# A change to a kernel

A Trainium2 kernel in Tile for eight cores. Each change is traced through the code before it is run; then its result is given, and at the end why.

## The inputs

From the reference program:

~~~python
D_MODEL = 2048
BATCH = 1
SEQ = 256
DEPTH = 1
CTX_LEN = 256
GRID_W = 64
N_BRANCH = 4
BRANCH_W = D_MODEL // N_BRANCH
GROUP_W = 128
N_GROUPS = BRANCH_W // GROUP_W
N_IN_SLICES = 8
IN_W = N_IN_SLICES * BRANCH_W
POOL_WINDOWS = (2, 4, 8, 16)
CHUNK = 128
CONV_W = 4
LRU_C = 8.0
NA_HEADS = N_GROUPS
NA_HEAD_DIM = GROUP_W
NA_WIN_R = 8
NA_WIN_C = 16
D_FF = -(-(8 * D_MODEL) // (3 * 256)) * 256
EPS = 1e-6
NEG_INF = -1e30
kernel_name = "hybrid_pool_sgu_rglru_natten_gated_merge"
_drawn_inputs = setup_float32
def setup_float32(seed: int = 0) -> dict:
    key = jax.random.key(0)
    ks = jax.random.split(key, 32)
    f32 = jnp.float32
    D = D_MODEL
    def nrm(k, shape, std):
        return jax.random.normal(k, shape, f32) * std
    a_c = jax.random.uniform(ks[21], (DEPTH, 2, BRANCH_W), f32, 0.9, 0.999)
    a_base = a_c ** (1.0 / LRU_C)
    return {
        "x": nrm(ks[0], (BATCH, SEQ, D), 1.0),
        "c": nrm(ks[1], (BATCH, D), 1.0),
        "ctx": nrm(ks[2], (BATCH, CTX_LEN, D), 1.0),
        "c_ctx": nrm(ks[3], (D,), 1.0),
        "w_mod": nrm(ks[4], (DEPTH, D, 6 * D), 0.5 * D ** -0.5),
        "b_mod": nrm(ks[5], (DEPTH, 6 * D), 0.02),
        "g_mix": 1.0 + nrm(ks[6], (DEPTH, D), 0.02),
        "g_ffn": 1.0 + nrm(ks[7], (DEPTH, D), 0.02),
        "g_final": 1.0 + nrm(ks[8], (D,), 0.02),
        "w_in": nrm(ks[9], (DEPTH, D, IN_W), D ** -0.5),
        "w_pool": nrm(ks[10], (DEPTH, N_GROUPS, GROUP_W, GROUP_W), GROUP_W ** -0.5),
        "pool_scale": 1.0 + nrm(ks[11], (DEPTH, BRANCH_W), 0.1),
        "gmlp_ln_g": 1.0 + nrm(ks[12], (DEPTH, BRANCH_W), 0.02),
        "w_sp": nrm(ks[13], (DEPTH, N_GROUPS, CHUNK, CHUNK), CHUNK ** -0.5),
        "b_sp": 1.0 + nrm(ks[14], (DEPTH, N_GROUPS, CHUNK), 0.1),
        "conv_w": nrm(ks[15], (DEPTH, CONV_W, BRANCH_W), CONV_W ** -0.5),
        "conv_b": nrm(ks[16], (DEPTH, BRANCH_W), 0.02),
        "w_rg": nrm(ks[17], (DEPTH, 2, N_GROUPS, GROUP_W, GROUP_W), GROUP_W ** -0.5),
        "b_rg": nrm(ks[18], (DEPTH, 2, BRANCH_W), 0.1),
        "w_ig": nrm(ks[19], (DEPTH, 2, N_GROUPS, GROUP_W, GROUP_W), GROUP_W ** -0.5),
        "b_ig": nrm(ks[20], (DEPTH, 2, BRANCH_W), 0.1),
        "lru_lam": jnp.log(a_base) - jnp.log1p(-a_base),
        "rpb": nrm(ks[22], (DEPTH, NA_HEADS, 2 * NA_WIN_R - 1, 2 * NA_WIN_C - 1), 0.1),
        "w_branch": nrm(ks[23], (DEPTH, N_BRANCH, BRANCH_W, D), BRANCH_W ** -0.5),
        "w_gate": nrm(ks[24], (DEPTH, D, N_BRANCH, D), D ** -0.5),
        "w_out": nrm(ks[25], (DEPTH, D, D), D ** -0.5),
        "w_ffn_gate": nrm(ks[26], (DEPTH, D, D_FF), D ** -0.5),
        "w_ffn_up": nrm(ks[27], (DEPTH, D, D_FF), D ** -0.5),
        "w_ffn_down": nrm(ks[28], (DEPTH, D_FF, D), D_FF ** -0.5),
    }
def setup_float32(seed=0):
    import zlib
    import numpy as np
    out = dict(_drawn_inputs(seed))
    spreads = {}
    factors = {'g_mix': 5.79,
     'g_ffn': 33.597,
     'g_final': 23.021,
     'pool_scale': 14.576,
     'gmlp_ln_g': 67.16,
     'b_sp': 14.015,
     'b_rg': 23.971,
     'b_ig': 20.673,
     'rpb': 200.0,
     'conv_b': 10.387}
    for name, (base, spread) in spreads.items():
        noise = np.random.default_rng([zlib.crc32(name.encode()), seed]).standard_normal(out[name].shape)
        drawn = base * np.exp(spread * noise) if base else spread * noise
        out[name] = __import__('jax').numpy.asarray(drawn.astype(out[name].dtype))
    for name, factor in factors.items():
        out[name] = (out[name] * factor).astype(out[name].dtype)
    return out
def setup_inputs():
    return {k: jnp.asarray(v).astype(jnp.bfloat16) for k, v in setup_float32(0).items()}
~~~

## The kernel

This version passes the check below. Parts that the changes do not touch are left out, as marked.

~~~python
from contextlib import ExitStack
from concourse import mybir
import concourse.bass as bass
AF = mybir.ActivationFunctionType
OP = mybir.AluOpType
BF = mybir.dt.bfloat16
F32 = mybir.dt.float32
ET = mybir.EngineType
AX = ("core_a", "core_b", "hbm")
GX = ("core_a", "core_b")
G8 = [list(range(8))]
EPS = 1e-6
NEG = -1e30
FB = 704
def input_shard_spec():
    return {
        "w_gate": (None, None, None, AX),
        "w_branch": (None, None, None, AX),
        "w_out": (None, None, AX),
        "w_ffn_gate": (None, None, AX),
        "w_ffn_up": (None, None, AX),
        "w_ffn_down": (None, None, AX),
# ... lines 23 to 36 left out
def kernel(tc, ins, outs):
    nc = tc.nc
    V, S, PE, PL, SP = nc.vector, nc.scalar, nc.tensor, nc.gpsimd, nc.sync
    es = ExitStack()
    with es:
        p1 = es.enter_context(tc.sbuf_pool(name="p1", bufs=1, reuse_waits="tile"))
        ring = es.enter_context(tc.sbuf_pool(name="ring", bufs=6))
        psp = es.enter_context(tc.psum_pool(name="psp", bufs=8))
        keep = late = fp = p1
        def bank(dt=F32):
            return psp.tile([128, 512] if dt == F32 else [128, 1024], dt, name="ps", tag="ps")
        hx = keep.tile([128, 8, 516], BF, name="hx")
        cx = keep.tile([128, 8, 512], BF, name="cx")
        m1g = keep.tile([128, 8, 4, 2], F32, name="m1g")
        m2g = keep.tile([128, 8, 4], F32, name="m2g")
        stg = keep.tile([128, 8, 4], F32, name="stg")
        ag = [keep.tile([128, 8, 6, 128], BF, name=f"ag{h}") for h in range(2)]
        rx, rc = ag[0][:, :, 0:2, :].rearrange("p r a b -> p r (a b)"), ag[0][:, :, 2:4, :].rearrange("p r a b -> p r (a b)")
# ... lines 55 to 58 left out
        shared = [hx, cx, m1g, m2g, stg, *ag]
        cc = es.enter_context(tc.collective(replica_groups=G8, sems=18, shared_outs=[t[:] for t in shared]))
        incs = {}
        def send(i, dst, src, a2a=False):
            pat = "R p S f -> S p R f" if a2a else "R p f -> S p R f"
            if len(dst.shape) == 4:
                dst = dst.rearrange("p r a b -> p r (a b)")
            kw = {"rearrange": pat} if a2a else {"repeat": pat}
            incs[i] = (cc.remote_dma_broadcast_einops(dst, src, remote_sem=cc.sems[i], **kw), dst)
        def wait(i):
            inc, dst = incs[i]
            cc.wait_inc(cc.sems[i], inc, acquire=[dst])
        pv = V.partition_id()
        pd = SP.partition_id()
        pa = S.partition_id()
        rows = lambda a: a.rearrange("(a b) -> a b", b=128)
        bmod = rows(ins["b_mod"][0])
        vr1 = keep.tile([48, 128], BF, name="vr1")
        S.dma_start(out=vr1[0:16, :], in_=rows(ins["c"][0]))
        S.dma_start(out=vr1[16:32, :], in_=rows(ins["c_ctx"][:]))
        S.dma_start(out=vr1[32:48, :], in_=rows(ins["g_mix"][0]))
        ident = keep.tile([128, 128], BF, name="ident")
        PL.memset(ident[:], 0.0)
        PL.affine_select(out=ident[:], in_=ident[:], compare_op=OP.not_equal, fill=1.0, base=0,
                         pattern=[[-1, 128]], channel_multiplier=1)
        epst = keep.tile([128, 1], F32, name="epst")
        V.memset(epst[:], EPS)
        ones = keep.tile([128, 128], BF, name="ones")
        V.memset(ones[:], 1.0)
        tab = keep.tile([128, 3, 8], F32, name="tab")
# ... lines 89 to 93 left out
        cv = keep.tile([128, 3, 1], F32, name="cv")
        V.tensor_copy(cv[:], tab[:, :, bass.ds(pv, 1)])
        hw, hh, fl = cv[:, 0, :], cv[:, 1, :], cv[:, 2, :]
        vr2 = keep.tile([26, 128], BF, name="vr2")
        vr4 = keep.tile([8, 128], BF, name="vr4")
        vr3 = keep.tile([4, 128], BF, name="vr3")
        VC1 = keep.tile([128, 48], F32, name="VC1")
        VC2 = keep.tile([128, 38], F32, name="VC2")
        tiny = keep.tile([128, 2], F32, name="tiny")
        scr = keep.tile([1, 128], BF, name="scr")
        with tc.manual_schedule(engines={ET.PE, ET.SP, ET.Pool, ET.DVE, ET.Activation}):
            nthr = [0]
            def hold(ap):
                i = nthr[0]
                nthr[0] += 1
                SP.dma_start(out=scr[0:1, i * 2:i * 2 + 2], in_=ap[0:1, 0:2])
            hist = []
            def load(out, in_, probe, depth=3):
                if len(hist) >= depth and len(hist) % 2 == 0:
                    hold(hist[-depth])
                SP.dma_start(out=out, in_=in_)
                hist.append(probe)
            xcn = ring.tile([128, 2, 2048], BF, name="rg", tag="rg")
# ... lines 117 to 121 left out
            for i in range(2):
                w = ring.tile([128, 8, 512], BF, name="rg", tag="rg")
# ... lines 124 to 130 left out
            T = st(1) * 1536 + st(2) * 512 + st(4) * 1536 + st(5) * 512 - st(7) * 1024
# ... lines 132 to 138 left out
            ss = keep.tile([64, 4], F32, name="ss")
            CUT = 1152
# ... lines 141 to 150 left out
            th32 = p1.tile([128, 32], F32, name="th32")
# ... lines 152 to 156 left out
            xs = p1.tile([128, 16, 32], BF, name="xs", tag="sel")
            cs_ = p1.tile([128, 16, 32], BF, name="cs_", tag="cs")
            V.tensor_copy(xs[:], pbv[:, :, 0, :])
            send(0, hx[:, :, 0:512], xs[:].rearrange("p a b -> p (a b)"))
            sc = keep.tile([128, 2, 16], BF, name="sc")
# ... lines 162 to 164 left out
            xo = p1.tile([128, 2, 256], BF, name="xo", tag="uq")
            SP.dma_start(out=xo[:], in_=ins["x"][0].rearrange("(t p) d -> p t d", p=128)[:, :, bass.ds(pd * 256, 256)])
            win_d = ins["w_in"][0].rearrange("(k p) c -> p k c", p=128)
            winw = [ring.tile([128, 8, 512], BF, name="rg", tag="rg") for _ in range(2)]
            def load_win(i, q):
                ks = slice(i * 8 + q * 4, i * 8 + q * 4 + 4)
                for c, off in ((0, offP), (256, offQ)):
                    SP.dma_start(out=winw[i][:, q * 4:q * 4 + 4, c:c + 256], in_=win_d[:, ks, bass.ds(off, 256)])
            load_win(0, 0)
            m1 = p1.tile([128, 4, 2], F32, name="m1")
            negI = p1.tile([128, 128], BF, name="negI")
# ... lines 176 to 179 left out
            D = p1.tile([128, 2, 128], F32, name="D", tag="D")
            PL.iota(D[:], pattern=[[128, 2], [-1, 128]], base=0, channel_multiplier=1,
                    allow_small_or_imprecise_dtypes=True)
            tt = p1.tile([128, 128], F32, name="tt", tag="tt")
            PL.iota(tt[:], pattern=[[1, 128]], base=0, channel_multiplier=0, allow_small_or_imprecise_dtypes=True)
            zc = p1.tile([128, 2, 260], BF, name="zc", tag="zc")
# ... lines 186 to 201 left out
            load_win(0, 1)
            load_win(1, 0)
            load_win(1, 1)
            wpool = p1.tile([128, 128], BF, name="wpool")
            wsp = p1.tile([128, 128], BF, name="wsp")
            wrg = p1.tile([128, 128], BF, name="wrg")
            wig = p1.tile([128, 128], BF, name="wig")
            bspb = p1.tile([128, 128], BF, name="bspb")
            biasT = p1.tile([128, 4, 64], BF, name="biasT")
            wgd = ins["w_gate"][0].rearrange("(k p) n c -> p k n c", p=128)
            def load256(view):
                w = ring.tile([128, 16, 256], BF, name="rg", tag="rg")
                for q in range(2):
                    load(w[:, q * 8:q * 8 + 8, :], view[:, q * 8:q * 8 + 8, :], w[0:1, q * 8, 0:16])
                return w
            gw = [load256(wgd[:, :, 0, :])]
            rpb = ins["rpb"]
            for rr in range(2):
                src = bass.AP(rpb, (pd & 1) * (-62) + (7 - rr) * 31 - 48, [[1, 64], [31, 4], [1, 64]])
                SP.dma_start(out=biasT[rr * 64:rr * 64 + 64], in_=src)
            for o_, i_ in ((wsp, ins["w_sp"][0, 0]), (wrg, ins["w_rg"][0, 0, 0]), (wig, ins["w_ig"][0, 0, 0])):
                SP.dma_start(out=o_[:], in_=i_)
            gw.append(load256(wgd[:, :, 1, :]))
            for o_, i_ in ((wpool, ins["w_pool"][0, 0]), (bspb, ins["b_sp"][0, 0].partition_broadcast(128))):
                SP.dma_start(out=o_[:], in_=i_)
            gw.append(load256(wgd[:, :, 2, :]))
            for i, a in ((0, bmod[bass.ds(pd * 4 + 48, 4), :]), (4, bmod[bass.ds(pd * 2 + 32, 2), :]), (6, bmod[bass.ds(pd * 2 + 80, 2), :])):
                SP.dma_start(out=vr4[i:i + a.shape[0], :], in_=a)
            gw.append(load256(wgd[:, :, 3, :]))
            wb = load256(ins["w_branch"][0].rearrange("n (k p) c -> p (n k) c", p=128))
            ssw = []
            for i in range(2):
                w = ring.tile([128, 8, 512], BF, name="rg", tag="rg")
                for q in range(2):
                    k0 = i * 8 + q * 4
                    load(w[:, q * 4:q * 4 + 4, :], wmod[:, k0:k0 + 4, bass.ds(pd * 512 + 6144, 512)], w[0:1, q * 4, 0:16])
                ssw.append(w)
            g1w = load256(wmod[:, :, bass.ds(pd * 256 + 4096, 256)])
            wo = load256(ins["w_out"][0].rearrange("(k p) c -> p k c", p=128))
            wf = p1.tile([128, 16, 2, FB], BF, name="wf")
            fgd = ins["w_ffn_gate"][0].rearrange("(k p) c -> p k c", p=128)
            fud = ins["w_ffn_up"][0].rearrange("(k p) c -> p k c", p=128)
            for c0, c1 in ((0, 384), (384, 704)):
                for u, d in enumerate((fgd, fud)):
                    for q in range(4):
                        load(wf[:, q * 4:q * 4 + 4, u, c0:c1], d[:, q * 4:q * 4 + 4, c0:c1], wf[0:1, q * 4, u, c0:c0 + 16])
            g2w = load256(wmod[:, :, bass.ds(pd * 256 + 10240, 256)])
            gfb = keep.tile([128, 256], BF, name="gfb")
            SP.dma_start(out=gfb[:], in_=ins["g_final"][bass.ds(pd * 256, 256)].partition_broadcast(128))
            wdt = [ring.tile([128, 16, 256], BF, name="rg", tag="rg") for _ in range(3)]
            wd5 = p1.tile([128, 4, 256], BF, name="wd5")
            fdd = ins["w_ffn_down"][0].rearrange("(r f) c -> r f c", f=FB)
            for r in range(8):
                i, o = divmod(r, 3)
                load(wdt[i][:, o * 5:o * 5 + 5, :], fdd[r, 0:640, :].rearrange("(j p) c -> p j c", p=128), wdt[i][0:1, o * 5, 0:16], 4)
            for e in range(2):
                SP.dma_start(out=wd5[e * 64:e * 64 + 64], in_=fdd[:, 640:704, :].rearrange("(r e) p c -> p r e c", e=2)[:, :, e, :])
            xoT = keep.tile([128, 2, 256], BF, name="xoT")
            pb = bank(BF)
            for cb in range(2):
                for t in range(2):
                    PE.transpose(pb[:, cb * 256 + t * 128:cb * 256 + t * 128 + 128], xo[:, t, cb * 128:cb * 128 + 128], ident[:])
            S.copy(xoT[:].rearrange("p a b -> p (a b)"), pb[:, 0:512])
            wait(0)
            wait(1)
            hT = p1.tile([128, 16, 256], BF, name="hT", tag="hT")
            cT = p1.tile([128, 16, 256], BF, name="cT", tag="cT")
            A1 = p1.tile([128, 2, 16], F32, name="A1")
# ... lines 270 to 272 left out
            for s, (src, dst) in enumerate(((hx, hT), (cx, cT))):
                if s == 1:
                    S.copy(cs_[:], pbv[:, :, 1, :])
                    send(2, cx[:], cs_[:].rearrange("p a b -> p (a b)"))
                    wait(2)
                for k in range(16):
# ... lines 279 to 285 left out
            hoff = p1.tile([128, 3], F32, name="hoff")
# ... lines 287 to 291 left out
            cnt = p1.tile([128, 128], F32, name="cnt", tag="cnt")
            rcn = p1.tile([128, 128], F32, name="rcn", tag="rcn")
            lo = p1.tile([128, 128], F32, name="lo", tag="lo")
# ... lines 295 to 298 left out
            bm = p1.tile([128, 2, 128], F32, name="bm", tag="bm")
            band = p1.tile([128, 2, 128], BF, name="band")
            be = p1.tile([128, 2, 128], F32, name="be", tag="be")
# ... lines 302 to 305 left out
            dg = p1.tile([128, 4, 128], BF, name="dg", tag="dg")
            for i in range(4):
                V.tensor_scalar(dg[:, i, :], ident[:], VC2[:, 24 + i:25 + i], None, op0=OP.mult)
            lk = p1.tile([128, 3], F32, name="lk")
# ... lines 310 to 313 left out
            px = [bank(), bank()]
# ... lines 315 to 318 left out
            for k in range(16):
                for t in range(2):
                    PE.matmul(pc[t][:, 0:256], cT[:, k, t * 128:t * 128 + 128], winw[k // 8][:, k % 8, 0:256], start=k == 0, stop=k == 15)
            sx = p1.tile([128, 2, 2, 2, 2, 128], BF, name="sx", tag="b4")
# ... lines 323 to 342 left out
            st6 = p1.tile([128, 2, 6], F32, name="st6")
            mv = p1.tile([128, 2, 2], F32, name="mv")
# ... lines 345 to 350 left out
            sq = p1.tile([128, 2, 2, 2, 2, 128], BF, name="sq", tag="c4")
# ... lines 352 to 356 left out
            gth = keep.tile([128, 2, 4, 256], BF, name="gth")
            gstate = [0, None]
            def fill(m):
                for _ in range(m):
                    i = gstate[0]
                    if i == 128:
                        return
                    n, cb, k = i // 32, i // 16 % 2, i % 16
                    if k == 0:
                        gstate[1] = bank()
                    PE.matmul(gstate[1][:, 0:256], gw[n][:, k, cb * 128:cb * 128 + 128], hT[:, k, :], start=k == 0, stop=k == 15)
                    if k == 15:
                        S.activation(gth[:, cb, n, :], gstate[1][:, 0:256], AF.Tanh, scale=0.5)
                    gstate[0] += 1
            wait(3)
            wait(15)
            wait(5)
            bit = lambda e: nc.s_assert_within(e, 0, 3, skip_runtime_bounds_check_because="three times one bit of pid")
# ... lines 375 to 379 left out
            sel = p1.tile([128, 3, 2, 128], BF, name="sel", tag="sel")
            hv = p1.tile([128, 3, 128], BF, name="hv")
            uq = p1.tile([128, 3, 256], BF, name="uq", tag="uq")
            cs = p1.tile([128, 3, 2, 128], BF, name="cs", tag="cs")
            stl = p1.tile([128, 2], F32, name="stl")
# ... lines 385 to 389 left out
            kT = p1.tile([128, 512], BF, name="kT", tag="kT")
            qT = p1.tile([128, 128], BF, name="qT")
            zv = p1.tile([128, 512], BF, name="zv", tag="zv")
            wspT = p1.tile([128, 128], BF, name="wspT")
            uT = p1.tile([128, 128], BF, name="uT")
            gl = p1.tile([128, 256], BF, name="gl")
            lg = p1.tile([128, 256], BF, name="lg")
            gq = p1.tile([128, 256], F32, name="gq")
            nmx = p1.tile([128, 3], F32, name="nmx")
            pr = p1.tile([128, 512], BF, name="pr", tag="pr")
            prT = p1.tile([128, 4, 128], BF, name="prT", tag="prT")
            ys = p1.tile([128, 640], BF, name="ys")
            sg = p1.tile([128, 128], F32, name="sg", tag="tt")
            po = p1.tile([128, 128], BF, name="po")
            lrA = p1.tile([128, 4, 512], F32, name="lrA", tag="cT")
            lrB = p1.tile([128, 4, 512], F32, name="lrB", tag="lrB")
            thr, thi, t2, aa = (lrA[:, i, :] for i in range(4))
            av, sqt, hf, hbk = (lrB[:, i, :] for i in range(4))
            X, C = slice(256, 512), slice(0, 256)
            def conv(s, w):
                for i in range(4):
                    PE.matmul(pz[:, w], dg[:, i, :], zc[:, s, i:i + 256], start=i == 0, stop=i == 3)
                S.activation(zv[:, w], pz[:, w], AF.Identity, bias=VC2[:, 28:29])
            def lru_gates(w):
                PE.matmul(pR[:, w], wrg[:], zv[:, w], start=True, stop=True)
                PE.matmul(pI[:, w], wig[:], zv[:, w], start=True, stop=True)
                S.activation(thr[:, w], pR[:, w], AF.Tanh, scale=0.5, bias=lk[:, 1:2])
                S.activation(av[:, w], thr[:, w], AF.Exp, scale=lk[:, 0:1], bias=lk[:, 0:1])
                S.activation(t2[:, w], thr[:, w], AF.Tanh, scale=lk[:, 0:1], bias=lk[:, 0:1])
                S.activation(thi[:, w], pI[:, w], AF.Tanh, scale=0.5, bias=lk[:, 2:3])
                V.tensor_tensor(aa[:, w], av[:, w], av[:, w], op=OP.mult)
                V.scalar_tensor_tensor(aa[:, w], aa[:, w], 1.0, t2[:, w], op0=OP.add, op1=OP.mult)
# ... lines 422 to 475 left out
            V.tensor_scalar(gl[:], gl[:], 0.5, None, op0=OP.mult)
# ... lines 477 to 485 left out
            V.tensor_tensor_scan(hf, av, thi, 0.0, op0=OP.mult, op1=OP.add)
            V.tensor_tensor_scan(hbk[:, 0:256][:, ::-1], av[:, 0:256][:, ::-1], thi[:, 0:256][:, ::-1], 0.0, op0=OP.mult, op1=OP.add)
            V.tensor_tensor_scan(hbk[:, 256:512][:, ::-1], av[:, 256:512][:, ::-1], thi[:, 256:512][:, ::-1], hbk[:, 0:1], op0=OP.mult, op1=OP.add)
            fill(8)
# ... lines 490 to 495 left out
            V.scalar_tensor_tensor(hf[:, X], hf[:, X], hoff[:, 2:3], gl[:], op0=OP.mult, op1=OP.mult)
            V.scalar_tensor_tensor(hbk[:, X], hbk[:, X], hh, gl[:], op0=OP.mult, op1=OP.mult)
            V.tensor_tensor(ys[:, 384:640], hf[:, X], hbk[:, X], op=OP.add)
            send(4, yg, ys[:])
            fill(128)
            lsum = p1.tile([128, 4, 256], BF, name="lsum")
            ygv = yg.rearrange("p (g d) f -> p g d f", d=2)
            def merge(h):
                pmm = [bank(), bank()]
                for n in (0, 1, 3, 2):
                    for cb in range(2):
                        for g in range(4):
                            mov = {0: yg[:, 2 * g + h, 256:384], 1: yg[:, 2 * g + h, 128:256],
                                   3: yg[:, 2 * g + h, 0:128], 2: lsum[:, g, h * 128:h * 128 + 128]}[n]
                            PE.matmul(pmm[cb][:, n * 128:n * 128 + 128], wb[:, n * 4 + g, cb * 128:cb * 128 + 128], mov,
                                      start=g == 0, stop=g == 3)
                prod = p1.tile([128, 2, 4, 128], F32, name="prod", tag="b4")
                md = p1.tile([128, 2, 128], BF, name="md", tag=f"md{h}")
                for cb in range(2):
                    V.scalar_tensor_tensor(prod[:, cb], gth[:, cb, :, h * 128:h * 128 + 128], 1.0,
                                           pmm[cb][:].rearrange("p (n t) -> p n t", n=4), op0=OP.add, op1=OP.mult)
                V.tensor_tensor(prod[:, :, 0:2], prod[:, :, 0:2], prod[:, :, 2:4], op=OP.add)
                V.tensor_tensor(md[:], prod[:, :, 0], prod[:, :, 1], op=OP.add)
                send(6 + h, mgg[h], md[:].rearrange("p a b -> p (a b)"))
# ... lines 520 to 530 left out
            m2 = p1.tile([128, 4], F32, name="m2")
# ... lines 532 to 536 left out
            gt1 = p1.tile([128, 2], F32, name="gt1")
# ... lines 538 to 542 left out
            A2 = p1.tile([128, 16], F32, name="A2")
            V.scalar_tensor_tensor(A2[:], m2f[:, 16:32], 1.0, VC2[:, 0:16], op0=OP.add, op1=OP.mult)
            xm = [p1.tile([128, 2, 128], BF, name=f"xm{h}") for h in range(2)]
            def outproj(h):
                pq = bank()
                for cb in range(2):
                    for kb in range(16):
                        PE.matmul(pq[:, cb * 128:cb * 128 + 128], wo[:, kb, cb * 128:cb * 128 + 128],
                                  mgg[h][:, kb // 2, kb % 2, :], start=kb == 0, stop=kb == 15)
                for cb in range(2):
                    V.scalar_tensor_tensor(xm[h][:, cb, :], pq[:, cb * 128:cb * 128 + 128], gt1[:, cb:cb + 1],
                                           xoT[:, cb, h * 128:h * 128 + 128], op0=OP.mult, op1=OP.add)
                send(9 + h, xg[h], xm[h][:].rearrange("p a b -> p (a b)"))
            outproj(0)
            outproj(1)
            wait(9)
            wait(10)
            wft = p1.tile([128, 16, 2, 64], BF, name="wft", tag="hT")
            for u in range(2):
                PL.tensor_copy(wft[:, :, u, :], wf[:, :, u, 640:704])
            bgu = p1.tile([128, 12], F32, name="bgu")
            act = [p1.tile([128, 6, 128], BF, name=f"act{h}") for h in range(2)]
            xA = [p1.tile([128, 16, 130], BF, name=f"xA{h}", tag=t) for h, t in ((0, "lrB"), (1, "cT"))]
            rB = [p1.tile([128, 128], F32, name=f"rB{h}", tag=("tt", "cnt")[h]) for h in range(2)]
            sqr = [None, None]
            def ffn_in(h):
                V.tensor_copy(xA[h][:, :, 128:129], m2f[:, 0:16].unsqueeze(2))
                for k in range(16):
                    V.tensor_scalar(xA[h][:, k, 0:128], xg[h][:, k // 2, k % 2, :], A2[:, k:k + 1], None, op0=OP.mult)
                sqr[h] = p1.tile([128, 8, 256], BF, name="sqr", tag=("c4", "b4")[h])
                S.activation(sqr[h][:], xg[h].rearrange("p r a b -> p r (a b)"), AF.Square)
            def ffn_up(h, js):
                for j in js:
                    pp = bank()
                    if j < 5:
                        for u in range(2):
                            for k in range(16):
                                PE.matmul(pp[:, u * 256:u * 256 + 129], wf[:, k, u, j * 128:j * 128 + 128], xA[h][:, k, 0:129],
                                          start=k == 0, stop=k == 15)
                    else:
                        for k in range(16):
                            PE.matmul(pp[:, 0:129], wft[:, k].rearrange("p u c -> p (u c)"), xA[h][:, k, 0:129],
                                      start=k == 0, stop=k == 15)
                    if j == 0:
                        pr2 = bank()
                        for k in range(16):
                            PE.matmul(pr2[:, 0:128], ones[:], sqr[h][:, k // 2, k % 2 * 128:k % 2 * 128 + 128], start=k == 0, stop=k == 15)
                        S.activation(rB[h][:], pr2[:, 0:128], AF.Sqrt, scale=1.0 / 2048, bias=epst[:])
                        V.reciprocal(rB[h][:], rB[h][:])
                    t1 = p1.tile([128, 2, 128], F32, name="t1", tag=("D", "bm")[j % 2])
                    s1 = p1.tile([128, 128], F32, name="s1", tag=("rcn", "lo")[j % 2])
                    if j < 5:
                        ppv = pp[:].rearrange("p (u t) -> p u t", u=2)
                        if h == 0:
                            V.tensor_copy(bgu[:, 2 * j:2 * j + 2], ppv[:, :, 128])
                        V.tensor_tensor(t1[:], ppv[:, :, 0:128], rB[h][:].unsqueeze(1).broadcast_to([128, 2, 128]), op=OP.mult)
                        S.activation(s1[:], t1[:, 0], AF.Silu, bias=bgu[:, 2 * j:2 * j + 1])
                        V.scalar_tensor_tensor(act[h][:, j, :], t1[:, 1], bgu[:, 2 * j + 1:2 * j + 2], s1[:], op0=OP.add, op1=OP.mult)
                    else:
                        for u in range(2):
                            ps_ = slice(u * 64, u * 64 + 64)
                            if h == 0:
                                V.tensor_copy(bgu[0:64, 10 + u:11 + u], pp[ps_, 128:129])
                            V.tensor_tensor(t1[0:64, u], pp[ps_, 0:128], rB[h][ps_], op=OP.mult)
                        S.activation(s1[0:64], t1[0:64, 0], AF.Silu, bias=bgu[0:64, 10:11])
                        V.scalar_tensor_tensor(s1[0:64], t1[0:64, 1], bgu[0:64, 11:12], s1[0:64], op0=OP.add, op1=OP.mult)
                        V.tensor_scalar(act[h][0:64, 5, :], s1[0:64], hoff[0:64, 2:3], None, op0=OP.mult)
                        V.tensor_scalar(act[h][64:128, 5, :], s1[0:64], hh[0:64], None, op0=OP.mult)
            xmt, gtb = [], p1.tile([128, 256], F32, name="gtb", tag="zc")
            def residual_rows(h):
                pt = bank(BF)
                for cb in range(2):
                    PE.transpose(pt[:, cb * 128:cb * 128 + 128], xm[h][:, cb, :], ident[:])
                t = p1.tile([128, 256], BF, name="xmt", tag=f"xmt{h}")
                S.copy(t[:], pt[:, 0:256])
                xmt.append(t)
            ffn_in(0)
            ffn_in(1)
            def send_act(i, h, q):
                send(i, ag[h][:, :, q * 3:q * 3 + 3, :], act[h][:, q * 3:q * 3 + 3, :].rearrange("p a b -> p (a b)"))
            ffn_up(0, range(0, 3))
            send_act(16, 0, 0)
            ffn_up(1, range(0, 3))
            send_act(17, 1, 0)
            ffn_up(0, range(3, 6))
            wait(16)
            wait(17)
            send_act(11, 0, 1)
            wait(11)
            ffn_up(1, range(3, 6))
            send_act(12, 1, 1)
            wait(12)
# ... lines 635 to 639 left out
            g2c = p1.tile([128, 2], F32, name="g2c")
            gt2 = p1.tile([128, 2, 128], BF, name="gt2")
# ... lines 642 to 647 left out
            ob = ring.tile([128, 2, 8, 256], BF, name="rg", tag="rg")
            so = [p1.tile([128, 258], BF, name=f"so{h}") for h in range(2)]
            sm = [p1.tile([128, 3], F32, name=f"sm{h}") for h in range(2)]
            pos = [bank(), bank()]
            tls = [None, None]
            def down_mm(h):
                for j in range(5):
                    for r in range(8):
                        PE.matmul(pos[h][:, 0:256], ag[h][:, r, j, :], wdt[r // 3][:, r % 3 * 5 + j, :], start=r == 0 and j == 0, stop=False)
                for r in range(4):
                    PE.matmul(pos[h][:, 0:256], tls[h][:, r, :], wd5[:, r, :], start=False, stop=r == 3)
            def tail_sum(h):
                tls[h] = p1.tile([128, 4, 128], BF, name="tl", tag=("pr", "prT")[h])
                agv = ag[h][:].rearrange("p (r e) j t -> p r e j t", e=2)
                V.tensor_tensor(tls[h][:], agv[:, :, 0, 5, :], agv[:, :, 1, 5, :], op=OP.add)
            def finish_rows(h):
                xn = p1.tile([128, 256], F32, name="xn2", tag=("zv", "kT")[h])
                jk = p1.tile([128, 256], F32, name="jk", tag=("be", "dg")[h])
                V.tensor_tensor(xn[:], pos[h][:, 0:256], gtb[:], op=OP.mult)
                V.tensor_tensor(xn[:], xn[:], xmt[h][:], op=OP.add)
                S.activation(jk[:], xn[:], AF.Square, accum_out=sm[h][:, 2:3])
                V.tensor_tensor(so[h][:, 0:256], xn[:], gfb[:], op=OP.mult)
                V.tensor_copy(so[h][:, 256:257], sm[h][:, 2:3])
                V.tensor_tensor(so[h][:, 257:258], sm[h][:, 2:3], so[h][:, 256:257], op=OP.subtract)
                send(13 + h, fo[h], so[h][:])
                wait(13 + h)
            def store(h):
                V.tensor_reduce(sm[h][:, 0:1], fo[h][:, :, 256:258], axis=mybir.AxisListType.XY, op=OP.add)
                S.activation(sm[h][:, 1:2], sm[h][:, 0:1], AF.Sqrt, scale=1.0 / 2048, bias=epst[:])
                V.reciprocal(sm[h][:, 1:2], sm[h][:, 1:2])
                V.tensor_scalar(ob[:, h], fo[h][:, :, 0:256], sm[h][:, 1:2], None, op0=OP.mult)
                SP.dma_start(out=outs[0][0, h * 128:h * 128 + 128, :], in_=ob[:, h].rearrange("p a b -> p (a b)"))
# ... lines 680 to 688 left out
~~~

## The check

Each version is built for the chip and then run in the instruction-level simulator with its race detector on. The run must end, and the outputs must be finite and agree with the reference within bounds. A version can fail by a data race, a semaphore race, a deadlock, NaN or inf, wrong values, a read of memory that it has not written, or a refusal by the build. The simulator fills memory that was never written with NaN and refuses most reads of bytes that still belong to an earlier tile. Tile gives a tile its slot at its first write; tiles of one tag take their slots in the order in which the code first writes them, while other ready work may be reordered; a deadlock over slots is found when the kernel is built.

## Change 1, to the kernel above

~~~diff
--- before.py
+++ after.py
@@ -50,14 +50,14 @@
         m1g = keep.tile([128, 8, 4, 2], F32, name="m1g")
         m2g = keep.tile([128, 8, 4], F32, name="m2g")
         stg = keep.tile([128, 8, 4], F32, name="stg")
-        ag = [keep.tile([128, 8, 6, 128], BF, name=f"ag{h}") for h in range(2)]
-        rx, rc = ag[0][:, :, 0:2, :].rearrange("p r a b -> p r (a b)"), ag[0][:, :, 2:4, :].rearrange("p r a b -> p r (a b)")
+        ag = [keep.tile([128, 8, 6 + h, 128], BF, name=f"ag{h}") for h in range(2)]
+        rx, rc = ag[0][:, :, 0:2, :].rearrange("p r a b -> p r (a b)"), ag[1][:, :, 5:7, :].rearrange("p r a b -> p r (a b)")
         yg = ag[1][:, :, 0:5, :].rearrange("p r a b -> p r (a b)")
         mgg = [hx[:, :, h * 256:h * 256 + 256].rearrange("p r (a b) -> p r a b", a=2) for h in range(2)]
         xg = [cx[:, :, h * 256:h * 256 + 256].rearrange("p r (a b) -> p r a b", a=2) for h in range(2)]
         fo = [hx[:, :, h * 258:h * 258 + 258] for h in range(2)]
         shared = [hx, cx, m1g, m2g, stg, *ag]
-        cc = es.enter_context(tc.collective(replica_groups=G8, sems=18, shared_outs=[t[:] for t in shared]))
+        cc = es.enter_context(tc.collective(replica_groups=G8, sems=20, shared_outs=[t[:] for t in shared]))
         incs = {}
         def send(i, dst, src, a2a=False):
             pat = "R p S f -> S p R f" if a2a else "R p f -> S p R f"
@@ -162,15 +162,13 @@
             V.scalar_tensor_tensor(sc[:].rearrange("p a b -> p (a b)"), th32[:], 1.0, VC1[:, 0:32], op0=OP.add, op1=OP.mult)
             S.activation(tiny[:, 1:2], epst[:], AF.Sqrt)
             hold(xs[0:1, 0, 0:16])
-            xo = p1.tile([128, 2, 256], BF, name="xo", tag="uq")
-            SP.dma_start(out=xo[:], in_=ins["x"][0].rearrange("(t p) d -> p t d", p=128)[:, :, bass.ds(pd * 256, 256)])
             win_d = ins["w_in"][0].rearrange("(k p) c -> p k c", p=128)
             winw = [ring.tile([128, 8, 512], BF, name="rg", tag="rg") for _ in range(2)]
-            def load_win(i, q):
-                ks = slice(i * 8 + q * 4, i * 8 + q * 4 + 4)
+            def load_win(k0, k1):
+                i, a, b = k0 // 8, k0 % 8, (k1 - 1) % 8 + 1
                 for c, off in ((0, offP), (256, offQ)):
-                    SP.dma_start(out=winw[i][:, q * 4:q * 4 + 4, c:c + 256], in_=win_d[:, ks, bass.ds(off, 256)])
-            load_win(0, 0)
+                    SP.dma_start(out=winw[i][:, a:b, c:c + 256], in_=win_d[:, k0:k1, bass.ds(off, 256)])
+            load_win(0, 2)
             m1 = p1.tile([128, 4, 2], F32, name="m1")
             negI = p1.tile([128, 128], BF, name="negI")
             PL.memset(negI[:], 0.0)
@@ -199,9 +197,12 @@
                                    VC2[:, 34:38].unsqueeze(2).broadcast_to([128, 4, 2]), op0=OP.mult, op1=OP.add)
             send(1, m1g[:].rearrange("p r a b -> p r (a b)"), m1[:].rearrange("p a b -> p (a b)"))
             hold(m1[:].rearrange("p a b -> p (a b)").bitcast(BF))
-            load_win(0, 1)
-            load_win(1, 0)
-            load_win(1, 1)
+            load_win(2, 4)
+            load_win(4, 8)
+            load_win(8, 12)
+            load_win(12, 16)
+            xo = p1.tile([128, 2, 256], BF, name="xo", tag="uq")
+            SP.dma_start(out=xo[:], in_=ins["x"][0].rearrange("(t p) d -> p t d", p=128)[:, :, bass.ds(pd * 256, 256)])
             wpool = p1.tile([128, 128], BF, name="wpool")
             wsp = p1.tile([128, 128], BF, name="wsp")
             wrg = p1.tile([128, 128], BF, name="wrg")
@@ -214,54 +215,10 @@
                 for q in range(2):
                     load(w[:, q * 8:q * 8 + 8, :], view[:, q * 8:q * 8 + 8, :], w[0:1, q * 8, 0:16])
                 return w
-            gw = [load256(wgd[:, :, 0, :])]
-            rpb = ins["rpb"]
-            for rr in range(2):
-                src = bass.AP(rpb, (pd & 1) * (-62) + (7 - rr) * 31 - 48, [[1, 64], [31, 4], [1, 64]])
-                SP.dma_start(out=biasT[rr * 64:rr * 64 + 64], in_=src)
-            for o_, i_ in ((wsp, ins["w_sp"][0, 0]), (wrg, ins["w_rg"][0, 0, 0]), (wig, ins["w_ig"][0, 0, 0])):
-                SP.dma_start(out=o_[:], in_=i_)
-            gw.append(load256(wgd[:, :, 1, :]))
-            for o_, i_ in ((wpool, ins["w_pool"][0, 0]), (bspb, ins["b_sp"][0, 0].partition_broadcast(128))):
-                SP.dma_start(out=o_[:], in_=i_)
-            gw.append(load256(wgd[:, :, 2, :]))
-            for i, a in ((0, bmod[bass.ds(pd * 4 + 48, 4), :]), (4, bmod[bass.ds(pd * 2 + 32, 2), :]), (6, bmod[bass.ds(pd * 2 + 80, 2), :])):
-                SP.dma_start(out=vr4[i:i + a.shape[0], :], in_=a)
-            gw.append(load256(wgd[:, :, 3, :]))
-            wb = load256(ins["w_branch"][0].rearrange("n (k p) c -> p (n k) c", p=128))
-            ssw = []
-            for i in range(2):
-                w = ring.tile([128, 8, 512], BF, name="rg", tag="rg")
-                for q in range(2):
-                    k0 = i * 8 + q * 4
-                    load(w[:, q * 4:q * 4 + 4, :], wmod[:, k0:k0 + 4, bass.ds(pd * 512 + 6144, 512)], w[0:1, q * 4, 0:16])
-                ssw.append(w)
-            g1w = load256(wmod[:, :, bass.ds(pd * 256 + 4096, 256)])
-            wo = load256(ins["w_out"][0].rearrange("(k p) c -> p k c", p=128))
-            wf = p1.tile([128, 16, 2, FB], BF, name="wf")
-            fgd = ins["w_ffn_gate"][0].rearrange("(k p) c -> p k c", p=128)
-            fud = ins["w_ffn_up"][0].rearrange("(k p) c -> p k c", p=128)
-            for c0, c1 in ((0, 384), (384, 704)):
-                for u, d in enumerate((fgd, fud)):
-                    for q in range(4):
-                        load(wf[:, q * 4:q * 4 + 4, u, c0:c1], d[:, q * 4:q * 4 + 4, c0:c1], wf[0:1, q * 4, u, c0:c0 + 16])
-            g2w = load256(wmod[:, :, bass.ds(pd * 256 + 10240, 256)])
-            gfb = keep.tile([128, 256], BF, name="gfb")
-            SP.dma_start(out=gfb[:], in_=ins["g_final"][bass.ds(pd * 256, 256)].partition_broadcast(128))
-            wdt = [ring.tile([128, 16, 256], BF, name="rg", tag="rg") for _ in range(3)]
-            wd5 = p1.tile([128, 4, 256], BF, name="wd5")
-            fdd = ins["w_ffn_down"][0].rearrange("(r f) c -> r f c", f=FB)
-            for r in range(8):
-                i, o = divmod(r, 3)
-                load(wdt[i][:, o * 5:o * 5 + 5, :], fdd[r, 0:640, :].rearrange("(j p) c -> p j c", p=128), wdt[i][0:1, o * 5, 0:16], 4)
-            for e in range(2):
-                SP.dma_start(out=wd5[e * 64:e * 64 + 64], in_=fdd[:, 640:704, :].rearrange("(r e) p c -> p r e c", e=2)[:, :, e, :])
-            xoT = keep.tile([128, 2, 256], BF, name="xoT")
-            pb = bank(BF)
-            for cb in range(2):
-                for t in range(2):
-                    PE.transpose(pb[:, cb * 256 + t * 128:cb * 256 + t * 128 + 128], xo[:, t, cb * 128:cb * 128 + 128], ident[:])
-            S.copy(xoT[:].rearrange("p a b -> p (a b)"), pb[:, 0:512])
+            gw = []
+            wm = bank()
+            for _ in range(7):
+                PE.matmul(wm[:], ident[:], m1w[0][:, 0, :], start=True, stop=True)
             wait(0)
             wait(1)
             hT = p1.tile([128, 16, 256], BF, name="hT", tag="hT")
@@ -270,12 +227,9 @@
             for s in range(2):
                 V.scalar_tensor_tensor(A1[:, s, :].rearrange("p (a b) -> p a b", b=4), m1g[:, 4:8, :, s], 1.0,
                                        VC1[:, 32:48].rearrange("p (a b) -> p a b", b=4), op0=OP.add, op1=OP.mult)
-            for s, (src, dst) in enumerate(((hx, hT), (cx, cT))):
-                if s == 1:
-                    S.copy(cs_[:], pbv[:, :, 1, :])
-                    send(2, cx[:], cs_[:].rearrange("p a b -> p (a b)"))
-                    wait(2)
-                for k in range(16):
+            def modulate(s, ks):
+                src, dst = ((hx, hT), (cx, cT))[s]
+                for k in ks:
                     o_ = dst[:, k, :].rearrange("p (r t) -> p r t", r=8)
                     i_ = src[:, :, k * 32:k * 32 + 32]
                     bias = m1g[:, k // 4, k % 4, s:s + 1]
@@ -283,6 +237,17 @@
                         S.activation(o_, i_, AF.Identity, scale=A1[:, s, k:k + 1], bias=bias)
                     else:
                         V.tensor_scalar(o_, i_, A1[:, s, k:k + 1], bias, op0=OP.mult, op1=OP.add)
+            modulate(0, range(16))
+            S.copy(cs_[:], pbv[:, :, 1, :])
+            send(2, cx[:], cs_[:].rearrange("p a b -> p (a b)"))
+            wait(2)
+            hold(cs_[0:1, 0, 0:16])
+            gw.append(load256(wgd[:, :, 0, :]))
+            for rr in range(2):
+                src_ = bass.AP(ins["rpb"], (pd & 1) * (-62) + (7 - rr) * 31 - 48, [[1, 64], [31, 4], [1, 64]])
+                SP.dma_start(out=biasT[rr * 64:rr * 64 + 64], in_=src_)
+            for o_, i_ in ((wsp, ins["w_sp"][0, 0]), (wrg, ins["w_rg"][0, 0, 0]), (wig, ins["w_ig"][0, 0, 0])):
+                SP.dma_start(out=o_[:], in_=i_)
             hoff = p1.tile([128, 3], F32, name="hoff")
             V.tensor_scalar(hoff[:, 0:1], hh, 128.0, None, op0=OP.mult)
             V.tensor_scalar(hoff[:, 1:2], hw, -1.0, None, op0=OP.mult)
@@ -311,12 +276,13 @@
             V.tensor_scalar(lk[:, 0:1], lk[:, 0:1], -4.0, None, op0=OP.mult)
             V.tensor_scalar(lk[:, 1:3], VC2[:, 29:31], 0.5, None, op0=OP.mult)
             S.activation(tiny[:, 0:1], epst[:], AF.Sqrt)
+            modulate(1, range(8))
             px = [bank(), bank()]
             for k in range(16):
                 for t in range(2):
                     PE.matmul(px[t][:], hT[:, k, t * 128:t * 128 + 128], winw[k // 8][:, k % 8, :], start=k == 0, stop=k == 15)
             pc = [bank(), bank()]
-            for k in range(16):
+            for k in range(8):
                 for t in range(2):
                     PE.matmul(pc[t][:, 0:256], cT[:, k, t * 128:t * 128 + 128], winw[k // 8][:, k % 8, 0:256], start=k == 0, stop=k == 15)
             sx = p1.tile([128, 2, 2, 2, 2, 128], BF, name="sx", tag="b4")
@@ -340,6 +306,20 @@
                 PL.affine_select(out=bt[:, :, 16:64], in_=bt[:, :, 16:64], compare_op=OP.is_ge, fill=NEG,
                                  base=54, pattern=[[0, 4], [-1, 48]], channel_multiplier=-1)
             send(3, rx, sx[:].rearrange("p a b h t c -> p (a b h) (t c)"), a2a=True)
+            hold(sx[0:1, 0, 0, 0, 0, 0:16])
+            gw.append(load256(wgd[:, :, 1, :]))
+            for o_, i_ in ((wpool, ins["w_pool"][0, 0]), (bspb, ins["b_sp"][0, 0].partition_broadcast(128))):
+                SP.dma_start(out=o_[:], in_=i_)
+            modulate(1, range(8, 16))
+            for k in range(8, 16):
+                for t in range(2):
+                    PE.matmul(pc[t][:, 0:256], cT[:, k, t * 128:t * 128 + 128], winw[k // 8][:, k % 8, 0:256], start=k == 0, stop=k == 15)
+            xoT = keep.tile([128, 2, 256], BF, name="xoT")
+            pb = bank(BF)
+            for cb in range(2):
+                for t in range(2):
+                    PE.transpose(pb[:, cb * 256 + t * 128:cb * 256 + t * 128 + 128], xo[:, t, cb * 128:cb * 128 + 128], ident[:])
+            S.copy(xoT[:].rearrange("p a b -> p (a b)"), pb[:, 0:512])
             st6 = p1.tile([128, 2, 6], F32, name="st6")
             mv = p1.tile([128, 2, 2], F32, name="mv")
             for t in range(2):
@@ -354,6 +334,20 @@
             V.tensor_copy(sq[:, 0, :, 1].rearrange("p g t c -> p g (t c)"), sq[:, 0, :, 0].rearrange("p g t c -> p g (t c)"))
             V.tensor_copy(sq[:, 1].rearrange("p g h t c -> p (g h t c)"), sq[:, 0].rearrange("p g h t c -> p (g h t c)"))
             send(5, rc, sq[:].rearrange("p x g h t c -> p (x g h) (t c)"), a2a=True)
+            S.activation(tiny[:, 1:2], epst[:], AF.Tanh)
+            hold(sq[0:1, 0, 0, 0, 0, 0:16])
+            gw.append(load256(wgd[:, :, 2, :]))
+            for i, a in ((0, bmod[bass.ds(pd * 4 + 48, 4), :]), (4, bmod[bass.ds(pd * 2 + 32, 2), :]), (6, bmod[bass.ds(pd * 2 + 80, 2), :])):
+                SP.dma_start(out=vr4[i:i + a.shape[0], :], in_=a)
+            gw.append(load256(wgd[:, :, 3, :]))
+            wb = load256(ins["w_branch"][0].rearrange("n (k p) c -> p (n k) c", p=128))
+            ssw = []
+            for i in range(2):
+                w = ring.tile([128, 8, 512], BF, name="rg", tag="rg")
+                for q in range(2):
+                    k0 = i * 8 + q * 4
+                    load(w[:, q * 4:q * 4 + 4, :], wmod[:, k0:k0 + 4, bass.ds(pd * 512 + 6144, 512)], w[0:1, q * 4, 0:16])
+                ssw.append(w)
             gth = keep.tile([128, 2, 4, 256], BF, name="gth")
             gstate = [0, None]
             def fill(m):
@@ -392,13 +386,13 @@
             zv = p1.tile([128, 512], BF, name="zv", tag="zv")
             wspT = p1.tile([128, 128], BF, name="wspT")
             uT = p1.tile([128, 128], BF, name="uT")
-            gl = p1.tile([128, 256], BF, name="gl")
-            lg = p1.tile([128, 256], BF, name="lg")
+            gl = p1.tile([128, 256], BF, name="gl", tag="gl")
+            lg = p1.tile([128, 256], BF, name="lg", tag="lg")
             gq = p1.tile([128, 256], F32, name="gq")
             nmx = p1.tile([128, 3], F32, name="nmx")
             pr = p1.tile([128, 512], BF, name="pr", tag="pr")
             prT = p1.tile([128, 4, 128], BF, name="prT", tag="prT")
-            ys = p1.tile([128, 640], BF, name="ys")
+            ys = p1.tile([128, 640], BF, name="ys", tag="ys")
             sg = p1.tile([128, 128], F32, name="sg", tag="tt")
             po = p1.tile([128, 128], BF, name="po")
             lrA = p1.tile([128, 4, 512], F32, name="lrA", tag="cT")
@@ -484,8 +478,8 @@
             S.activation(ys[:, 256:384], pY[:, 128:256], AF.Copy, scale=VC2[:, 32:33])
             V.scalar_tensor_tensor(thi, thi, 0.5, sqt, op0=OP.mult, op1=OP.mult)
             V.tensor_tensor_scan(hf, av, thi, 0.0, op0=OP.mult, op1=OP.add)
-            V.tensor_tensor_scan(hbk[:, 0:256][:, ::-1], av[:, 0:256][:, ::-1], thi[:, 0:256][:, ::-1], 0.0, op0=OP.mult, op1=OP.add)
-            V.tensor_tensor_scan(hbk[:, 256:512][:, ::-1], av[:, 256:512][:, ::-1], thi[:, 256:512][:, ::-1], hbk[:, 0:1], op0=OP.mult, op1=OP.add)
+            PL.tensor_tensor_scan(hbk[:, 0:256][:, ::-1], av[:, 0:256][:, ::-1], thi[:, 0:256][:, ::-1], 0.0, op0=OP.mult, op1=OP.add)
+            PL.tensor_tensor_scan(hbk[:, 256:512][:, ::-1], av[:, 256:512][:, ::-1], thi[:, 256:512][:, ::-1], hbk[:, 0:1], op0=OP.mult, op1=OP.add)
             fill(8)
             for i in range(4):
                 v_ = sel[:, 2, i, :] if i < 2 else cs[:, 2, i - 2, :]
@@ -494,11 +488,32 @@
             V.scalar_tensor_tensor(sg[:], pG[:, 0:128], VC2[:, 33:34], bspb[:], op0=OP.mult, op1=OP.add)
             V.tensor_tensor(ys[:, 128:256], sg[:], uT[:], op=OP.mult)
             V.scalar_tensor_tensor(hf[:, X], hf[:, X], hoff[:, 2:3], gl[:], op0=OP.mult, op1=OP.mult)
-            V.scalar_tensor_tensor(hbk[:, X], hbk[:, X], hh, gl[:], op0=OP.mult, op1=OP.mult)
+            PL.scalar_tensor_tensor(hbk[:, X], hbk[:, X], hh, gl[:], op0=OP.mult, op1=OP.mult)
             V.tensor_tensor(ys[:, 384:640], hf[:, X], hbk[:, X], op=OP.add)
             send(4, yg, ys[:])
+            hold(ys[0:1, 384:400])
+            g1w = load256(wmod[:, :, bass.ds(pd * 256 + 4096, 256)])
+            wo = load256(ins["w_out"][0].rearrange("(k p) c -> p k c", p=128))
+            wf = p1.tile([128, 16, 2, FB], BF, name="wf")
+            fgd = ins["w_ffn_gate"][0].rearrange("(k p) c -> p k c", p=128)
+            fud = ins["w_ffn_up"][0].rearrange("(k p) c -> p k c", p=128)
+            for c0, c1 in ((0, 256), (256, 512), (512, 704)):
+                for u, d in enumerate((fgd, fud)):
+                    for q in range(2):
+                        load(wf[:, q * 8:q * 8 + 8, u, c0:c1], d[:, q * 8:q * 8 + 8, c0:c1], wf[0:1, q * 8, u, c0:c0 + 16])
+            g2w = load256(wmod[:, :, bass.ds(pd * 256 + 10240, 256)])
+            gfb = keep.tile([128, 256], BF, name="gfb")
+            SP.dma_start(out=gfb[:], in_=ins["g_final"][bass.ds(pd * 256, 256)].partition_broadcast(128))
+            wdt = [ring.tile([128, 16, 256], BF, name="rg", tag="rg") for _ in range(3)]
+            wd5 = p1.tile([128, 4, 256], BF, name="wd5")
+            fdd = ins["w_ffn_down"][0].rearrange("(r f) c -> r f c", f=FB)
+            for r in range(8):
+                i, o = divmod(r, 3)
+                load(wdt[i][:, o * 5:o * 5 + 5, :], fdd[r, 0:640, :].rearrange("(j p) c -> p j c", p=128), wdt[i][0:1, o * 5, 0:16], 4)
+            for e in range(2):
+                SP.dma_start(out=wd5[e * 64:e * 64 + 64], in_=fdd[:, 640:704, :].rearrange("(r e) p c -> p r e c", e=2)[:, :, e, :])
             fill(128)
-            lsum = p1.tile([128, 4, 256], BF, name="lsum")
+            lsum = p1.tile([128, 4, 256], BF, name="lsum", tag="lsum")
             ygv = yg.rearrange("p (g d) f -> p g d f", d=2)
             def merge(h):
                 pmm = [bank(), bank()]
@@ -561,7 +576,7 @@
             for u in range(2):
                 PL.tensor_copy(wft[:, :, u, :], wf[:, :, u, 640:704])
             bgu = p1.tile([128, 12], F32, name="bgu")
-            act = [p1.tile([128, 6, 128], BF, name=f"act{h}") for h in range(2)]
+            act = [p1.tile([128, 6, 128], BF, name=f"act{h}", tag=("lsum", "ys")[h]) for h in range(2)]
             xA = [p1.tile([128, 16, 130], BF, name=f"xA{h}", tag=t) for h, t in ((0, "lrB"), (1, "cT"))]
             rB = [p1.tile([128, 128], F32, name=f"rB{h}", tag=("tt", "cnt")[h]) for h in range(2)]
             sqr = [None, None]
@@ -613,25 +628,18 @@
                 pt = bank(BF)
                 for cb in range(2):
                     PE.transpose(pt[:, cb * 128:cb * 128 + 128], xm[h][:, cb, :], ident[:])
-                t = p1.tile([128, 256], BF, name="xmt", tag=f"xmt{h}")
+                t = p1.tile([128, 256], BF, name="xmt", tag=("gl", "lg")[h])
                 S.copy(t[:], pt[:, 0:256])
                 xmt.append(t)
             ffn_in(0)
             ffn_in(1)
             def send_act(i, h, q):
-                send(i, ag[h][:, :, q * 3:q * 3 + 3, :], act[h][:, q * 3:q * 3 + 3, :].rearrange("p a b -> p (a b)"))
-            ffn_up(0, range(0, 3))
-            send_act(16, 0, 0)
-            ffn_up(1, range(0, 3))
-            send_act(17, 1, 0)
-            ffn_up(0, range(3, 6))
-            wait(16)
-            wait(17)
-            send_act(11, 0, 1)
-            wait(11)
-            ffn_up(1, range(3, 6))
-            send_act(12, 1, 1)
-            wait(12)
+                send(i, ag[h][:, :, q * 2:q * 2 + 2, :], act[h][:, q * 2:q * 2 + 2, :].rearrange("p a b -> p (a b)"))
+                wait(i)
+            for q in range(3):
+                for h in range(2):
+                    ffn_up(h, range(q * 2, q * 2 + 2))
+                    send_act((11, 12, 16, 17, 18, 19)[q * 2 + h], h, q)
             residual_rows(0)
             residual_rows(1)
             for j in range(2):
@@ -658,7 +666,7 @@
                     PE.matmul(pos[h][:, 0:256], tls[h][:, r, :], wd5[:, r, :], start=False, stop=r == 3)
             def tail_sum(h):
                 tls[h] = p1.tile([128, 4, 128], BF, name="tl", tag=("pr", "prT")[h])
-                agv = ag[h][:].rearrange("p (r e) j t -> p r e j t", e=2)
+                agv = ag[h][:, :, 0:6, :].rearrange("p (r e) j t -> p r e j t", e=2)
                 V.tensor_tensor(tls[h][:], agv[:, :, 0, 5, :], agv[:, :, 1, 5, :], op=OP.add)
             def finish_rows(h):
                 xn = p1.tile([128, 256], F32, name="xn2", tag=("zv", "kT")[h])
~~~

### Trace

1. The diff, hunk by hunk.
   - `ag[1]` becomes `[128, 8, 7, 128]`; `rc` moves to `ag[1][:, :, 5:7, :]`; `sems` goes 18 to 20.
   - `xo` load moves down (tag "uq"); `load_win` takes k ranges (`winw`).
   - The bulk SP load block and the `xoT` transposes leave; seven `wm` matmuls enter on a new bank.
   - `modulate(s, ks)` replaces the loop; `cT` is made in two halves; loads return after `hold` calls on `cs_`, `sx`, `sq` and `ys`.
   - `pc` accumulates k 0..7, then 8..15 after `send(3)`; `xoT` follows.
   - Tags "gl", "lg", "ys" and "lsum" are named and reused by `xmt` and `act`.
   - Two backward scans and one `scalar_tensor_tensor` go to Pool.
   - `wf` loads run in three column chunks; the act gather runs in three pairs of blocks, with semaphores 11, 12, 16..19; `tail_sum` slices 0:6.

2. Shared layout. Per r, `ag[1]` has 7*128 = 896 columns. `yg` takes 0..639 and `rc` 640..895, which is 256 wide, the same as the `(t c)` payload of `sq`. They are disjoint, so can a fast core's `send(4)` strike a slow core's unread `rc`? No: the bytes differ. `rx` is alone in `ag[0]` columns 0..255 until the act gather.

3. Act gather over old data. For h=1, q=0 the destination is `ag[1]` blocks 0:2, inside `yg`. May a peer still be reading `yg` in `merge`? A core reaches `ffn_up` after `wait(9)` and `wait(10)`. Each `send(9 + h)` stands behind an `outproj` that reads `mgg[h]` from all cores, and a core's `send(6 + h)` carries `md`, computed from `pmm`, after its `yg` matmuls. Both halves are thus consumed everywhere. q=2 writes blocks 4:6, touching `rc` block 5; `rc` feeds the selected tiles before `send(4)`, still earlier. Block 6 is never read in the down projection: `down_mm` uses j 0..4, and `tail_sum` j 5 of the 0:6 slice. All read bytes arrive.

4. Semaphores. The tuple index is q*2+h: q=0 gives 11, 12; q=1 gives 16, 17; q=2 gives 18, 19. The top index is 19, under 20. The printed uses of 0..10 and 13..15 do not meet them. Each `wait(i)` follows its own `send(i)`, in the same order on all cores, so no core waits for a send placed behind another core's blocked wait.

5. `load_win`. (0,2): i=0, a=0, b=2. (2,4): a=2, b=4. (4,8): a=4, b=8. (8,12): i=1, a=0, b=4. (12,16): a=4, b=8. All 16 k rows of both column halves are written.

6. Ring order with 6 slots: xcn, two `m1w`, two `winw`, `gw0`; then `gw1` over xcn, `gw2` and `gw3` over `m1w`, `wb` and `ssw0` over `winw`, `ssw1` over `gw0`, then `g1w`, `wo`, `g2w` over `gw1..3`, `wdt` over `wb`, `ssw0`, `ssw1`, and `ob` over `g1w`. The order is unchanged. `ssw1` on SP waits for the first 32 fill matmuls. Does PE need a later SP load for these? `fill` reads only `gw` and `hT`, both issued earlier. `gw3` waits for the `wm` matmuls, whose operands are older. No cycle.

7. The new holds. `hold(cs_...)` waits for `S.copy`, after `modulate(0)`, which needs `winw` not at all. `hold(sx...)` needs `px`, whose `winw` loads stand earlier on SP. `hold(sq...)` needs `pc` and the layer statistics; `hold(ys...)` needs `wpool`, `wsp`, `wrg`, `wig`, `bspb`, `biasT`, all issued before it. `vr4` is first needed for the modulation constants; its printed load is ahead of `hold(ys...)`; its reader is left out. `scr` has room for 64 holds: 40 printed `load` calls give about 19, plus six or seven explicit ones.

8. The split `pc`. Does anything between the halves read it? `sx` has a, b, h, t, c: four 128-column blocks times a duplicate h fits the 512 columns of `px`; `sq` has two g blocks, fitting the 256 of `pc`, and comes after the second half. The writers of `sx` are left out; the shapes indicate `px`. Starting bits: the group has `start` at k=0 only, in its own bank, and the interleaved transposes use bank `pb`. By the Trainium skill's PSUM page only a first matmul in the same bank clears bits, so the partial sum survives.

9. `modulate`. `modulate(1, range(8))` writes `cT` k 0..7 ahead of the first `pc` loop, `range(8, 16)` the rest ahead of the second. `cx` is overwritten as `xg` only by `send(9)`, behind step 3's chain. `A1` and `m1g` are complete from `wait(1)`.

10. `wm`: a bf16 identity against `m1w[0][:, 0, :]`, 512 columns, one full fp32 bank, start and stop each time. It is never read, and the next bank tenant is another ordered tile. `m1w` is defined in left-out lines.

11. Tag reuse. `xo` (1024 bytes) is read by the transposes before `uq` is written. `xmt` is 512 bytes in "gl"/"lg", after those die. `act[0]` is 1536 bytes in "lsum" (2048), after `merge`; `act[1]` in "ys", grown from 1280 to 1536, after `send(4)` and the hold. Growth is 2048 for `ag` plus 256; about 4096 is saved, so space falls.

12. `wf` chunks 0:256, 256:512, 512:704, each in two k halves, cover everything; `wft` reads 640:704 after them. The load probes lie inside written bytes.

13. Pool operations. `hbk`, `av`, `thi`, `gl`, `hh` are all SBUF, so the Pool ban on PSUM is not met. The second scan reads `hbk[:, 0:1]`, written by the first on the same partitions, hence the same Q7 core under the Trainium skill's GPSIMD page; Tile also adds its dependency. `ys` on DVE then waits for Pool. Is `tensor_tensor_scan` itself legal on Pool? The Trainium skill does not say; this stays open, with no printed line against it.

14. Weighing: no certain fault was found. The riskiest new access is the reuse of `ag[1]` by the act sends over `yg` and `rc`, closed by `wait(9)`/`wait(10)` through `send(6 + h)`. The remaining doubt is the builder's acceptance of the Pool scans, then left-out readers. The forecast is a pass.

Verdict before the run: it passes the check (chance of passing: 71 in 100).

### Result

The version was refused by the build.

~~~text
ValueError: I-728: Engine Pool is invalid for TensorScalarPtr instruction. Must be DVE. A tensor_tensor_scan runs only on the Vector engine (DVE), and the compiler refuses the program. Use nc.vector.tensor_tensor_scan
~~~

## Trying a fix

Step 13 of the trace left open whether `tensor_tensor_scan` is legal on Pool, and this is the fault: I-728 refuses engine Pool for the TensorScalarPtr instruction. The change's two `PL.tensor_tensor_scan` lines bring it; both scans return to `V`. The same slip may sit in `PL.scalar_tensor_tensor` on `hbk[:, X]`, which returns too.

~~~diff
--- before.py
+++ after.py
@@ -479,6 +479,6 @@
             V.scalar_tensor_tensor(thi, thi, 0.5, sqt, op0=OP.mult, op1=OP.mult)
             V.tensor_tensor_scan(hf, av, thi, 0.0, op0=OP.mult, op1=OP.add)
-            PL.tensor_tensor_scan(hbk[:, 0:256][:, ::-1], av[:, 0:256][:, ::-1], thi[:, 0:256][:, ::-1], 0.0, op0=OP.mult, op1=OP.add)
-            PL.tensor_tensor_scan(hbk[:, 256:512][:, ::-1], av[:, 256:512][:, ::-1], thi[:, 256:512][:, ::-1], hbk[:, 0:1], op0=OP.mult, op1=OP.add)
+            V.tensor_tensor_scan(hbk[:, 0:256][:, ::-1], av[:, 0:256][:, ::-1], thi[:, 0:256][:, ::-1], 0.0, op0=OP.mult, op1=OP.add)
+            V.tensor_tensor_scan(hbk[:, 256:512][:, ::-1], av[:, 256:512][:, ::-1], thi[:, 256:512][:, ::-1], hbk[:, 0:1], op0=OP.mult, op1=OP.add)
             fill(8)
             for i in range(4):
@@ -489,5 +489,5 @@
             V.tensor_tensor(ys[:, 128:256], sg[:], uT[:], op=OP.mult)
             V.scalar_tensor_tensor(hf[:, X], hf[:, X], hoff[:, 2:3], gl[:], op0=OP.mult, op1=OP.mult)
-            PL.scalar_tensor_tensor(hbk[:, X], hbk[:, X], hh, gl[:], op0=OP.mult, op1=OP.mult)
+            V.scalar_tensor_tensor(hbk[:, X], hbk[:, X], hh, gl[:], op0=OP.mult, op1=OP.mult)
             V.tensor_tensor(ys[:, 384:640], hf[:, X], hbk[:, X], op=OP.add)
             send(4, yg, ys[:])
~~~

The three instructions stand again on the engine that ran them in the passing kernel, with the same operands and order, so I-728 has no printed source left. No tile, slot or semaphore is added. The refusal stopped the build early, so a race on the shared buffers `ag`, a slot deadlock from the moved loads or a fault in left-out lines may still be hidden. The moved loads and `rc` were traced without a fault, so a pass is more likely. Chance of passing: 66 in 100.

The patched version passed the check.

The run confirms that with both scans back on `V` the kernel passes the check; it was not run on a chip. This cures the fault. It gives up the part of the change that put the backward branch of `hbk` on Pool. `PL.scalar_tensor_tensor` was returned on a guess in the same patch, so no run shows whether that line alone would have been refused.

## Why change 1 failed

The rule that decides the case comes from the message itself: `tensor_tensor_scan` has one engine, Vector, whatever its operands, their memory or their order. `PL` is `nc.gpsimd`, so the prefix alone makes each scan a Pool instruction. Before the change both backward scans stood on `V`, beside the forward scan into `hf`, and that kept them legal.

On a chip. The build refuses this version, so no program exists and nothing reaches a chip.

The trace in hindsight. Step 13 asked the deciding question and then left it open "with no printed line against it". A missing prohibition was treated as leave to run. The diff showed the sign: the printed lines before the change use the scan only on `V`, and three lines change engine prefix and nothing else. Step 13 also never asked the same question of `PL.scalar_tensor_tensor`, which the patched version no longer has. Step 14 then named the reuse of `ag[1]` the riskiest point and forecast a pass, which was wrong; the patched version keeps that reuse and passed.

Step 8 says that only a first matmul clears the bits and calls the transposes interleaved. A bf16 transpose clears its bank's bits too. These transposes write bank `pb` and stand after the second half of `pc`, so its conclusion is unaffected.

Steps 3 and 4 speak of `wait(i)` as if it stopped a core. Here it declares the count, itself holds no engine, and makes this core's later accesses to the acquired buffer wait. In step 3 the order comes from `ffn_in` reading `xg`, so that conclusion stands, but step 4's "blocked wait" is not how the code works. Step 9 says that `cx` is overwritten as `xg` "only by `send(9)`"; `send(10)` writes its other half, `xg[1]`, behind the same chain.

To carry over. When a change moves an instruction to another engine by its prefix alone, check that the engine implements that instruction before checking its operands. A `tensor_tensor_scan` stays on the Vector engine.
